# Transformer trunk with retention, gated convolutional feed-forward and dilated-window attention layers

A Trainium2 kernel in Tile, and a series of changes to it. Each change is traced through the code, then its result is given.

The kernel runs retention, a gated feed-forward layer, attention and a second feed-forward layer over 512 tokens, with the residual in four `x` tiles and the layer sums in four `m` tiles. Weights come by DMA into `raw` tiles; ScalarE and the DVE split each into `whi` and `wlo`, and `mm3` forms a product from three matmuls that add up in PSUM. PSUM's eight banks are shared out as two `tr`, four `mm` and two `po` slots. Python generators, stepped by `_weave` and `_take`, interleave the code of one stage with the projections of the next. Tile derives all semaphores and slot waits from which instruction reads or writes which tile.

## The inputs

The reference program's inputs, by name, type and shape:

~~~text
x: float32 [1, 512, 1024]
ret_w_in: float32 [1, 1024, 6144]
ret_w_out: float32 [1, 2048, 1024]
ret_gn_gain: float32 [1, 2048]
kv_norm: float32 [1024]
att_w_kv: float32 [1024, 6144]
att_w_q: float32 [1, 1024, 3072]
att_w_o: float32 [1, 1024, 1024]
norm_mix_pre: float32 [2, 1024]
norm_mix_post: float32 [2, 1024]
norm_ffn_pre: float32 [2, 1024]
norm_ffn_post: float32 [2, 1024]
ffn_w_up: float32 [2, 1024, 5632]
ffn_conv_w: float32 [2, 3, 2816]
ffn_conv_b: float32 [2, 2816]
ffn_w_down: float32 [2, 2816, 1024]
~~~

## The kernel

This version passes the check below.

~~~python
from contextlib import ExitStack
from itertools import chain
import numpy as np
import concourse.bass as bass
import concourse.tile as tile
from concourse import mybir
from concourse._compat import with_exitstack
F32 = mybir.dt.float32
F32R = mybir.dt.float32r
BF16 = mybir.dt.bfloat16
AF = mybir.ActivationFunctionType
ALU = mybir.AluOpType
PSUM = bass.MemoryType.PSUM
P = 128
SEQ = 512
D = 1024
NB = SEQ // P
KT = D // P
RET_HEADS = 4
HEADS = 16
HD = 64
FF = 2816
FT = FF // P
EPS = 1e-6
NEG = -1e30
def _tables():
    f32 = np.float32
    tok = np.arange(SEQ)
    inv = (f32(1.0) / np.power(f32(10000.0), np.linspace(0.0, 1.0, 128, dtype=f32), dtype=f32)).astype(f32)
    ang = (inv[:, None] * tok.astype(f32)[None, :]).astype(f32).astype(np.float64)
    rot = np.stack([np.cos(ang), np.sin(ang)], axis=1)
    lg = np.log((1.0 - 2.0 ** (-5.0 - np.arange(RET_HEADS))).astype(f32)).astype(f32).astype(np.float64)
    diff = tok[None, :] - tok[:P, None]
    dec = np.where(diff[None] >= 0, np.exp(np.maximum(diff, 0)[None] * lg[:, None, None]), 0.0) / 16.0
    q, k = np.arange(P)[:, None], np.arange(2 * P)[None, :]
    dist = q + P - k
    m1 = np.where((dist >= 0) & (dist <= P), 0.0, NEG)
    k = k[:, :P]
    m2 = np.where(k <= q, 0.0, NEG)
    m3 = np.where((k <= q) & (k % 4 == q % 4), 0.0, NEG)
    mask = np.concatenate([m1, m2, m3], axis=1)
    inv = np.power(f32(500000.0), -np.arange(0, 16, 2).astype(f32) / f32(16.0), dtype=f32)
    ang = (inv[:, None] * tok.astype(f32)[None, :]).astype(f32).astype(np.float64)
    rope = np.zeros((P, 2, SEQ))
    rope[:, 0] = 1.0
    for h in (0, HD):
        rope[h : h + 8, 0] = rope[h + 8 : h + 16, 0] = np.cos(ang)
        rope[h : h + 8, 1] = -np.sin(ang)
        rope[h + 8 : h + 16, 1] = np.sin(ang)
    ts = {"rot": rot, "dec": dec, "ident": np.eye(P), "mask": mask, "rope": rope}
    return {n: np.ascontiguousarray(t.astype(f32)) for n, t in ts.items()}
def _run(gen):
    for _ in gen:
        pass
def _take(gen, n):
    for _ in range(n):
        next(gen)
def _weave(gen, fill, per):
    due = 0.0
    for _ in gen:
        due += per
        while due >= 1:
            due -= 1
            next(fill, None)
@with_exitstack
def trunk(ctx: ExitStack, tc: tile.TileContext, a, out):
    nc = tc.nc
    const = ctx.enter_context(tc.tile_pool(name="const", bufs=1))
    wts = ctx.enter_context(tc.tile_pool(name="wts", bufs=1))
    norm = ctx.enter_context(tc.tile_pool(name="norm", bufs=1))
    small = ctx.enter_context(tc.tile_pool(name="small", bufs=6))
    ps = ctx.enter_context(tc.tile_pool(name="ps", bufs=2, space=PSUM))
    x = [const.tile([P, D], F32, name=f"x{b}", tag=f"x{b}") for b in range(NB)]
    m = [const.tile([P, D], F32, name=f"m{b}", tag=f"m{b}") for b in range(NB)]
    hi = const.tile([P, KT, SEQ], F32R, name="hT_hi")
    lo = const.tile([P, KT, SEQ], F32R, name="hT_lo")
    ident = const.tile([P, P], F32, name="ident")
    nc.sync.dma_start(out=x[0], in_=a["x"][0:P, :])
    nc.sync.dma_start(out=ident, in_=a["ident"])
    nhalf = const.tile([P, 1], F32, name="nhalf")
    nc.gpsimd.memset(nhalf, -0.5)
    blk = lambda b: slice(b * P, (b + 1) * P)
    half = lambda c: slice(c * 512, (c + 1) * 512)
    cols = [const.tile([P, P], F32, name=f"cols{l}", tag=f"cols{l}") for l in range(2)]
    def load_cols(l):
        rows = small.tile([P, P], F32, name="rows", tag="rows", bufs=1)
        nc.sync.dma_start(out=rows[0:66, :], in_=a["ffn_conv_w"][l].rearrange("i (f p) -> (i f) p", p=P))
        nc.sync.dma_start(out=rows[66:88, :], in_=a["ffn_conv_b"][l].rearrange("(f p) -> f p", p=P))
        n = 88
        if l == 0:
            nc.sync.dma_start(out=rows[88:104, :], in_=a["ret_gn_gain"][0].rearrange("(f p) -> f p", p=P))
            nc.sync.dma_start(out=rows[104:112, :], in_=a["kv_norm"].rearrange("(f p) -> f p", p=P))
            nc.sync.dma_start(out=rows[112:120, :], in_=a["norm_mix_pre"][1].rearrange("(f p) -> f p", p=P))
            n = 120
        pt = ps.tile([P, 512], F32, name="pt", tag="tr")
        nc.tensor.transpose(out=pt[:, 0:n], in_=rows[0:n, :], identity=ident[0:n, 0:n])
        nc.vector.tensor_copy(out=cols[l][:, 0:n], in_=pt[:, 0:n])
    def gain_rows(row):
        t = norm.tile([P, D], F32, name="gain", tag="gain", bufs=2)
        nc.sync.dma_start(out=t, in_=row.partition_broadcast(P))
        return t
    def fetch(src, gain=None):
        raw = wts.tile([P, D], F32, name="raw", tag="raw", bufs=RAW)
        dst = raw if len(src.shape) == 2 else raw.rearrange("p (k n) -> p k n", n=src.shape[2])
        nc.sync.dma_start(out=dst, in_=src)
        if gain is not None:
            nc.gpsimd.tensor_mul(out=dst, in0=dst, in1=gain.unsqueeze(2).broadcast_to(list(src.shape)))
        return raw
    def parts(raw):
        lo = wts.tile([P, D], F32R, name="wlo", tag="wlo", bufs=WB)
        hi = wts.tile([P, D], F32R, name="whi", tag="whi", bufs=WB)
        nc.scalar.copy(out=hi, in_=raw)
        nc.vector.tensor_sub(out=lo, in0=raw, in1=hi.bitcast(F32))
        return hi, lo
    def unit(src, gain=None):
        return parts(fetch(src, gain))
    RAW, WB = 3, 5
    def cols_of(w, n0, nt=1, k0=0):
        nk = D // (P * nt)
        return w[k0 : k0 + nk * P, n0 : n0 + nt * P].rearrange("(k p) n -> p k n", p=P)
    def cols_unit(w, n0, nt=1, k0=0, gain=None):
        return unit(cols_of(w, n0, nt, k0), gain)
    def split(src, hi, lo, scale=None):
        if scale is None:
            nc.scalar.copy(out=hi, in_=src)
            nc.vector.tensor_sub(out=lo, in0=src, in1=hi.bitcast(F32))
        else:
            nc.scalar.activation(hi, src, AF.Copy, scale=scale)
            nc.vector.scalar_tensor_tensor(
                out=lo, in0=src, scalar=scale, in1=hi.bitcast(F32), op0=ALU.mult, op1=ALU.subtract
            )
    def mm3(o, l, r, start, stop):
        nc.tensor.matmul(o, lhsT=l[0], rhs=r[0], start=start, stop=False)
        nc.tensor.matmul(o, lhsT=l[0], rhs=r[1], start=False, stop=False)
        nc.tensor.matmul(o, lhsT=l[1], rhs=r[0], start=False, stop=stop)
    def rstd(v, tag):
        r = small.tile([P, 1], F32, name="r_" + tag, tag="r_" + tag)
        nc.gpsimd.tensor_tensor(out=r, in0=v, in1=nhalf, op=ALU.pow)
        return r
    def squares(t, ss, c):
        junk = norm.tile([P, 512], BF16, name="junk", tag="junk", bufs=1)
        nc.scalar.activation(junk, t[:, half(c)], AF.Square, scale=D**-0.5, accum_out=ss[:, c : c + 1])
    def rms(ss):
        v = small.tile([P, 1], F32, name="v_rms", tag="v_rms")
        nc.gpsimd.tensor_scalar(
            out=v, in0=ss[:, 0:1], scalar1=ss[:, 1:2], scalar2=EPS, op0=ALU.add, op1=ALU.add
        )
        return rstd(v, "rms")
    def prenorm(b, gain):
        ss = small.tile([P, 2], F32, name="ss", tag="ss")
        for c in range(2):
            squares(x[b], ss, c)
        r = rms(ss)
        yield
        hs = []
        for c in range(2):
            h = norm.tile([P, 512], F32, name="h", tag="h", bufs=4)
            if gain is None:
                nc.vector.tensor_scalar(out=h, in0=x[b][:, half(c)], scalar1=r, scalar2=None, op0=ALU.mult)
            else:
                nc.vector.scalar_tensor_tensor(
                    out=h, in0=x[b][:, half(c)], scalar=r, in1=gain[:, half(c)], op0=ALU.mult, op1=ALU.mult
                )
            hs.append(h)
        yield
        for c in range(2):
            pt = ps.tile([P, 4, P], F32, name="pt", tag="tr")
            for j in range(4):
                nc.tensor.transpose(out=pt[:, j, :], in_=hs[c][:, blk(j)], identity=ident)
            split(pt, hi[:, c * 4 : c * 4 + 4, blk(b)], lo[:, c * 4 : c * 4 + 4, blk(b)])
    def accumulate(src, dst, first):
        if first:
            nc.scalar.copy(out=dst, in_=src)
        else:
            nc.vector.tensor_add(out=dst, in0=src, in1=dst)
    def contract(left, w, first, tag="po", after=None):
        for b in range(NB):
            for c in range(2):
                po = ps.tile([P, 512], F32, name="po", tag=tag, bufs=4 if tag == "mm" else 2)
                for j in range(len(w)):
                    mm3(po, left(j, b), (w[j][0][:, half(c)], w[j][1][:, half(c)]), j == 0, j == len(w) - 1)
                    if j < len(w) - 1:
                        yield
                accumulate(po, m[b][:, half(c)], first)
                if after is not None:
                    after(b, c)
                yield
    ordered = {mybir.EngineType.PE, mybir.EngineType.DVE, mybir.EngineType.Activation, mybir.EngineType.Pool}
    def finish(left, w, row, then, ahead=(), tag="po"):
        gain = gain_rows(row)
        ss, steps, raws, units = {}, {}, [], []
        def block(b):
            r = rs[b]
            for c in range(2):
                xs = x[b][:, half(c)]
                nc.vector.scalar_tensor_tensor(
                    out=xs, in0=m[b][:, half(c)], scalar=r, in1=xs, op0=ALU.mult, op1=ALU.add
                )
                if then is None:
                    nc.sync.dma_start(out=out[blk(b), half(c)], in_=xs)
            if then is not None:
                yield from then(b)
        rs = {}
        def after(b, c):
            if c == 0:
                ss[b] = small.tile([P, 2], F32, name="ss", tag="ss")
                steps[b] = block(b)
            mb = m[b][:, half(c)]
            squares(m[b], ss[b], c)
            nc.gpsimd.tensor_mul(out=mb, in0=mb, in1=gain[:, half(c)])
            if c == 0:
                if b >= 1:
                    next(steps[b - 1], None)
                if b >= 2:
                    next(steps[b - 2], None)
                if ahead and b in (1, 2):
                    raws.append(fetch(*ahead[b - 1]))
            else:
                rs[b] = rms(ss[b])
                if ahead and b == 1:
                    units.append(parts(raws[0]))
                if ahead and b == 2:
                    raws.append(fetch(*ahead[2]))
                if ahead and b == 3:
                    units.append(parts(raws[1]))
                if b >= 1:
                    next(steps[b - 1], None)
        _run(contract(left, w, False, tag, after))
        if ahead:
            units.append(parts(raws[2]))
        next(steps[NB - 1], None)
        def one():
            next(steps[NB - 2], None)
            units.append(unit(*ahead[3]))
            next(steps[NB - 1])
        return units, [one, lambda: next(steps[NB - 1], None)]
    def retention(pool, post, then, ahead):
        w_in, w_out = a["ret_w_in"][0], a["ret_w_out"][0]
        with pool as tmp:
            rot = tmp.tile([P, 2, SEQ], F32, name="rot", bufs=1)
            def proj_rows(n0, evac, by_block=False):
                pm = [ps.tile([P, 512], F32, name="pm", tag="mm", bufs=4) for _ in range(NB)]
                def part(u, w, b):
                    for j in range(2):
                        k = u * 2 + j
                        r = [t[:, half(j)] for t in w]
                        mm3(pm[b], (hi[:, k, blk(b)], lo[:, k, blk(b)]), r, k == 0, k == KT - 1)
                        yield
                load = lambda u: cols_unit(w_in, n0, nt=4, k0=u * 2 * P)
                if by_block:
                    w = [load(u) for u in range(4)]
                    for b in range(NB):
                        _run(prenorm(b, gpre))
                        for u in range(4):
                            yield from part(u, w[u], b)
                else:
                    for u in range(4):
                        w = load(u)
                        for b in range(NB):
                            yield from part(u, w, b)
                for b in range(NB):
                    evac(b, pm[b])
            def rotated(n0, name):
                t = tmp.tile([P, 2, SEQ], F32, name=name, tag=name, bufs=1)
                p = []
                for i in range(2):
                    pm = ps.tile([P, 512], F32, name="pm", tag="mm", bufs=4)
                    w = cols_unit(w_in, n0 + i * P)
                    for k in range(KT):
                        mm3(pm, [t[:, blk(k)] for t in w], (hi[:, k, :], lo[:, k, :]), k == 0, k == KT - 1)
                        yield
                    p.append(pm)
                u = [tmp.tile([P, SEQ], F32, name="t", tag="t", bufs=3) for _ in range(2)]
                for i in range(2):
                    nc.vector.tensor_mul(out=t[:, i, :], in0=p[i], in1=rot[:, 0, :])
                    nc.vector.tensor_mul(out=u[1 - i], in0=p[i], in1=rot[:, 1, :])
                nc.vector.tensor_sub(out=t[:, 0, :], in0=t[:, 0, :], in1=u[0])
                nc.vector.tensor_add(out=t[:, 1, :], in0=t[:, 1, :], in1=u[1])
                return t
            def project(h, res):
                g = [tmp.tile([P, 512], F32, name="g", tag="g", bufs=4) for _ in range(NB)]
                v = [[tmp.tile([P, 512], F32R, name=n, tag=n, bufs=4) for n in ("vh", "vl")] for _ in range(NB)]
                yield from proj_rows(
                    4 * D + h * 512, lambda b, p: nc.scalar.activation(g[b], p, AF.Silu), by_block=h == 0
                )
                if h == 0:
                    nc.sync.dma_start(out=rot, in_=a["rot"])
                    load_cols(0)
                    load_cols(1)
                q = yield from rotated(h * 256, "q")
                k = yield from rotated(D + h * 256, "k")
                yield from proj_rows(2 * D + h * 512, lambda b, p: split(p, *v[b]))
                res += [q, k, v, g]
            def attend(h, u_, q, k, v, g):
                tag = "po" if h < last else "mm"
                dec = tmp.tile([P, SEQ], F32, name="dec", tag="dec", bufs=1)
                nc.sync.dma_start(out=dec, in_=a["dec"][h])
                st = []
                for kb in range(NB):
                    n = SEQ - kb * P
                    s = ps.tile([P, 512], F32, name="s", tag=tag, bufs=4 if tag == "mm" else 2)
                    for j in range(2):
                        nc.tensor.matmul(
                            s[:, 0:n],
                            lhsT=k[:, j, kb * P : (kb + 1) * P],
                            rhs=q[:, j, kb * P :],
                            start=j == 0,
                            stop=j == 1,
                        )
                    t = tmp.tile([P, SEQ], F32, name="t", tag="t", bufs=3)
                    nc.vector.tensor_mul(out=t[:, 0:n], in0=s[:, 0:n], in1=dec[:, 0:n])
                    st.append([tmp.tile([P, n], F32R, name=f"s{c}{kb}", tag=f"s{c}{kb}", bufs=1) for c in "hl"])
                    split(t[:, 0:n], *st[kb])
                    yield
                if h < RET_HEADS - 1:
                    uh = tmp.tile([P, 4, SEQ], F32R, name="uh", tag="uh", bufs=1)
                    ul = tmp.tile([P, 4, SEQ], F32R, name="ul", tag="ul", bufs=1)
                else:
                    uh, ul = hi[:, 0:4, :], lo[:, 0:4, :]
                u_ += [uh, ul]
                us = []
                for b in range(NB):
                    y = ps.tile([P, 512], F32, name="y", tag=tag, bufs=4 if tag == "mm" else 2)
                    for kb in range(b + 1):
                        c = (b - kb) * P
                        mm3(y, [t[:, c : c + P] for t in st[kb]], v[kb], kb == 0, kb == b)
                    bn = small.tile([P, 6], F32, name="bn", tag="bn")
                    mv = small.tile([P, 2], F32, name="mv", tag="mv")
                    nc.vector.bn_stats(out=bn, in_=y)
                    nc.vector.bn_aggr(out=mv, in_=bn)
                    v_gn = small.tile([P, 1], F32, name="v_gn", tag="v_gn")
                    nc.vector.tensor_scalar(out=v_gn, in0=mv[:, 1:2], scalar1=EPS, scalar2=None, op0=ALU.add)
                    r = rstd(v_gn, "gn")
                    u = tmp.tile([P, 512], F32, name="u", tag="t", bufs=3)
                    nc.vector.scalar_tensor_tensor(
                        out=u, in0=y, scalar=mv[:, 0:1], in1=g[b], op0=ALU.subtract, op1=ALU.mult
                    )
                    nc.vector.tensor_scalar(out=u, in0=u, scalar1=r, scalar2=None, op0=ALU.mult)
                    us.append(u)
                    yield
                    if b > 0:
                        transposed(h, b - 1, us[b - 1], uh, ul)
                        yield
                yield
                transposed(h, NB - 1, us[NB - 1], uh, ul)
                yield
            def transposed(h, b, u, uh, ul):
                pt = ps.tile([P, 512], F32, name="pt", tag="tr")
                for j in range(4):
                    nc.tensor.transpose(out=pt[:, blk(j)], in_=u[:, blk(j)], identity=ident)
                for j in range(4):
                    gain = cols[0][:, 88 + h * 4 + j : 89 + h * 4 + j]
                    split(pt[:, blk(j)], uh[:, j, blk(b)], ul[:, j, blk(b)], gain)
            def out_weights(h):
                return [unit(w_out[(h * 4 + j) * P : (h * 4 + j + 1) * P, :]) for j in range(4)]
            def out_left(u):
                return lambda j, b: [t[:, j, blk(b)] for t in u]
            def project_out(h, u):
                yield from contract(out_left(u), out_weights(h), h == 0)
            gpre = gain_rows(a["norm_mix_pre"][0])
            for b in range(1, NB):
                nc.sync.dma_start(out=x[b], in_=a["x"][blk(b), :])
            last = RET_HEADS - 1
            cur, u = [], []
            _run(project(0, cur))
            for h in range(1, RET_HEADS):
                nxt, u = [], []
                fill = project(h, nxt)
                _weave(attend(h - 1, u, *cur), fill, 2.5)
                _run(fill)
                if h < last:
                    _run(project_out(h - 1, u))
                cur = nxt
            fill = project_out(last - 1, u)
            u = []
            _weave(attend(last, u, *cur), fill, 2)
            _run(fill)
            w = out_weights(last)
            return finish(out_left(u), w, post, then, ahead)
    def ffn_first(l):
        w_up = a["ffn_w_up"][l]
        return [(cols_of(w_up, f * P + g * FF),) for f in range(2) for g in range(2)]
    def ffn(l, pool, post, then, late, ahead=()):
        w_up, w_down = a["ffn_w_up"][l], a["ffn_w_down"][l]
        cw = lambda i, f: cols[l][:, i * FT + f : i * FT + f + 1]
        with pool as tmp:
            def up_mm(pm, w, s):
                for k in range(KT):
                    c = slice(k * P, (k + 1) * P)
                    mm3(pm[:, s], (w[0][:, c], w[1][:, c]), (hi[:, k, s], lo[:, k, s]), k == 0, k == KT - 1)
            def gated(f, pg, pv):
                t = tmp.tile([P, SEQ], F32, name="conv", tag="conv", bufs=2)
                nc.scalar.activation(t, pg, AF.Identity, bias=cw(3, f), scale=cw(2, f))
                for i in (1, 0):
                    d = 2 - i
                    nc.vector.scalar_tensor_tensor(
                        out=t[:, d:], in0=pg[:, : SEQ - d], scalar=cw(i, f), in1=t[:, d:], op0=ALU.mult, op1=ALU.add
                    )
                nc.scalar.activation(t, t, AF.Gelu_apprx_tanh)
                act = tmp.tile([P, SEQ], F32, name="act", tag="act", bufs=2)
                nc.vector.tensor_mul(out=act, in0=t, in1=pv)
                ah = tmp.tile([P, SEQ], F32R, name="ah", tag="ah", bufs=9)
                al = tmp.tile([P, SEQ], F32R, name="al", tag="al", bufs=9)
                split(act, ah, al)
                return ah, al
            def up(f):
                w = cols_unit(w_up, f * P), cols_unit(w_up, FF + f * P)
                pm = [ps.tile([P, 512], F32, name="pm", tag="mm", bufs=4) for _ in range(2)]
                for g in range(2):
                    up_mm(pm[g], w[g], slice(0, SEQ))
                return gated(f, *pm)
            def up_first(units, late):
                pm = [ps.tile([P, 512], F32, name="pm", tag="mm", bufs=4) for _ in range(4)]
                for i in range(4):
                    if i == 3:
                        late[1]()
                    up_mm(pm[i], units[i], slice(0, SEQ // 2))
                    if i == 0:
                        late[0]()
                for i in range(4):
                    up_mm(pm[i], units[i], slice(SEQ // 2, SEQ))
                return [gated(f, pm[2 * f], pm[2 * f + 1]) for f in range(2)]
            def down(fs, act):
                w = [unit(w_down[f * P : (f + 1) * P, :]) for f in fs]
                return lambda j, b: [t[:, blk(b)] for t in act[j]], w
            bounds = [0, *range(2, FT + 1, 4)]
            prev = None
            for n, (f0, f1) in enumerate(zip(bounds, bounds[1:])):
                act = up_first(*late) if n == 0 else [up(f) for f in range(f0, f1)]
                if prev is not None:
                    _run(contract(*down(*prev), n == 1))
                prev = (range(f0, f1), act)
            l, w = down(*prev)
            return finish(l, w, post, then, ahead)
    w_kv, w_q, w_o = a["att_w_kv"], a["att_w_q"][0], a["att_w_o"][0]
    g_kv, g_q = cols[0][:, 104:112], cols[0][:, 112:120]
    def att_first():
        return [
            (cols_of(w_kv, 0), g_kv),
            (cols_of(w_q, 0), g_q),
            *((cols_of(w_kv, 3 * D, 2, u * 512), g_kv[:, u * 4 : u * 4 + 4]) for u in range(2)),
        ]
    def attention(pool, post, then, late, ahead):
        def row_cols(t, rb):
            return t[:, rb * P : (rb + 1) * P] if rb < 4 else t[:, rb - 4 :: 4]
        with pool as tmp:
            rope = tmp.tile([P, 2, SEQ], F32, name="rope", bufs=1)
            nc.sync.dma_start(out=rope, in_=a["rope"])
            mask = tmp.tile([P, 512], F32, name="mask", bufs=1)
            nc.sync.dma_start(out=mask, in_=a["mask"])
            vtiles = [tmp.tile([P, 2, 192], F32, name=f"v{i}", tag=f"v{i}") for i in range(16)]
            for v in vtiles:
                nc.gpsimd.memset(v[:, :, HD : 2 * HD], 1.0)
            slots = [m[i // 2][:, half(i % 2)] for i in range(8)]
            swap = [i + 8 if i < 8 else i - 8 if i < 16 else i for i in range(32)]
            def values(qd, g, res, w=None):
                pm = [ps.tile([P, 2, 256], F32, name="pm", tag="mm", bufs=4) for _ in range(2)]
                n0 = 3 * D + g * D + qd * 256
                if w is None:
                    w = [cols_unit(w_kv, n0, nt=2, k0=u * 512, gain=g_kv[:, u * 4 : u * 4 + 4]) for u in range(2)]
                vs = []
                for rb in range(4):
                    for k in range(KT):
                        l = [row_cols(t[:, k, :], rb + (4 if g else 0)) for t in (hi, lo)]
                        r = [t[:, (k % 4) * 256 : (k % 4 + 1) * 256] for t in w[k // 4]]
                        first, end = k == 0 and rb % 2 == 0, k == KT - 1 and rb % 2 == 1
                        mm3(pm[rb // 2][:, rb % 2, :], l, r, first, end)
                        if k % 2 == 1 and k < KT - 1:
                            yield
                    if rb % 2 == 1:
                        for i in (rb - 1, rb):
                            v = vtiles[(4 + 4 * g if g else qd % 2 * 4) + i]
                            nc.scalar.copy(
                                out=v.rearrange("p h (s d) -> p h s d", s=3)[:, :, 0:3:2, :],
                                in_=pm[rb // 2][:, i % 2, :].rearrange("p (h s d) -> p h s d", h=2, s=2),
                            )
                            vs.append(v)
                    if rb == 3:
                        res.append(vs)
                    yield
            def rotated(w, n0, gain, res, halves=1, wu=None):
                pm = ps.tile([P, 512], F32, name="pm", tag="mm", bufs=4)
                if wu is None:
                    wu = cols_unit(w, n0, gain=gain)
                n = SEQ // halves
                for i in range(halves):
                    s = slice(i * n, i * n + n)
                    for k in range(KT):
                        mm3(pm[:, s], [t[:, blk(k)] for t in wu], (hi[:, k, s], lo[:, k, s]), k == 0, k == KT - 1)
                        if k < KT - 1:
                            yield
                    if i < halves - 1:
                        yield
                t = slots.pop(0)
                slots.append(t)
                u = tmp.tile([P, SEQ], F32, name="sh", tag="sh", bufs=1)
                nc.vector.stream_shuffle(out=u, in_=pm, mask=swap)
                nc.vector.tensor_mul(out=t, in0=pm, in1=rope[:, 0, :])
                nc.gpsimd.tensor_mul(out=u, in0=u, in1=rope[:, 1, :])
                nc.gpsimd.tensor_add(out=t, in0=t, in1=u)
                res.append(t)
                yield
            def keys_queries(hp, ks, qs):
                for w, gain, res in ((w_kv, g_kv, ks), (w_q, g_q, qs)):
                    for g in range(3):
                        yield from rotated(w, g * D + hp * P, gain, res)
            def heads(hp, ks, qs, vs, res):
                mst = small.tile([P, 16], F32, name="mst", tag="mst", bufs=2)
                order = [4, 5, 6, 7, 0, 1, 2, 3] if hp == HEADS // 2 - 1 else list(range(8))
                sc = {}
                for rb in range(8):
                    pm = ps.tile([P, 2, 256], F32, name="sc", tag="tr")
                    t = tmp.tile([P, 2, 256], F32, name="p", tag="p", bufs=8)
                    for h in range(2):
                        hs = slice(h * HD, (h + 1) * HD)
                        if rb < 4:
                            n = P if rb == 0 else 2 * P
                            k = ks[0][hs, rb * P + P - n : rb * P + P]
                            src, dst, mk = pm[:, h, 0:n], t[:, h, 0:n], mask[:, 2 * P - n : 2 * P]
                            nc.tensor.matmul(src, lhsT=row_cols(qs[0][hs, :], rb), rhs=k, start=True, stop=True)
                        else:
                            for g in (1, 2):
                                nc.tensor.matmul(
                                    pm[:, h, (g - 1) * P : g * P],
                                    lhsT=row_cols(qs[g][hs, :], rb),
                                    rhs=row_cols(ks[g][hs, :], rb),
                                    start=True,
                                    stop=True,
                                )
                            src, dst, mk = pm[:, h, :], t[:, h, :], mask[:, 256:512]
                        nc.vector.tensor_tensor_reduce(
                            out=dst,
                            in0=src,
                            in1=mk,
                            scale=1.0,
                            scalar=NEG,
                            op0=ALU.add,
                            op1=ALU.max,
                            accum_out=mst[:, rb * 2 + h : rb * 2 + h + 1],
                        )
                    sc[rb] = t
                    yield
                yield
                pst = [ps.tile([2, SEQ], F32, name="pst", tag="tr") for _ in range(2)]
                for rb in range(8):
                    o = row_cols(pst[rb // 4], rb)
                    nc.tensor.transpose(out=o, in_=mst[:, rb * 2 : rb * 2 + 2], identity=ident)
                mx = tmp.tile([2, SEQ], F32, name="mx", tag="rc", bufs=1)
                nc.vector.tensor_copy(out=mx, in_=pst[0])
                nc.vector.tensor_max(out=mx, in0=pst[1], in1=mx)
                yield
                yield
                pnb = ps.tile([P, 512], F32, name="pnb", tag="tr")
                for rb in range(8):
                    nc.tensor.transpose(
                        out=pnb[:, rb * 2 : rb * 2 + 2], in_=row_cols(mx, rb), identity=ident[0:2, 0:2]
                    )
                nb = small.tile([P, 16], F32, name="nb", tag="nb", bufs=2)
                nc.vector.tensor_scalar(out=nb, in0=pnb[:, 0:16], scalar1=-0.125, scalar2=None, op0=ALU.mult)
                yield
                yield
                po = [ps.tile([P, SEQ], F32, name="po", tag="po") for _ in range(2)]
                def weights(i, rb):
                    n = 128 if rb == 0 else 256
                    for h in range(2):
                        c = rb * 2 + h
                        nc.scalar.activation(
                            sc[rb][:, h, 0:n], sc[rb][:, h, 0:n], AF.Exp, bias=nb[:, c : c + 1], scale=0.125
                        )
                    kbs = [1] if rb == 0 else [0, 1]
                    pt = ps.tile([P, 2, 2, P], F32, name="pt", tag="tr")
                    for h in range(2):
                        for kb in kbs:
                            c = 0 if rb == 0 else kb * P
                            nc.tensor.transpose(out=pt[:, h, kb, :], in_=sc[rb][:, h, c : c + P], identity=ident)
                    pT = tmp.tile([P, 2, 2, P], F32, name="pT", tag="pT", bufs=2)
                    s = slice(kbs[0], 2)
                    if i % 2:
                        nc.scalar.copy(out=pT[:, :, s, :], in_=pt[:, :, s, :])
                    else:
                        nc.vector.tensor_copy(out=pT[:, :, s, :], in_=pt[:, :, s, :])
                    return pT, kbs
                def apply(i, rb, pT, kbs):
                    for h in range(2):
                        for kb in kbs:
                            v = vs[0][rb - 1 + kb] if rb < 4 else vs[1 + kb][rb - 4]
                            nc.tensor.matmul(
                                row_cols(po[h], rb),
                                lhsT=v[:, hp % 2, h * HD : h * HD + P],
                                rhs=pT[:, h, kb, :],
                                start=i == 0 and kb == kbs[0],
                                stop=i == 7 and kb == 1,
                            )
                prev = None
                for i, rb in enumerate(order):
                    w = weights(i, rb)
                    if prev is not None:
                        apply(*prev)
                    prev = (i, rb, *w)
                    yield
                apply(*prev)
                o = tmp.tile([P, SEQ], F32, name="o", tag="o", bufs=8)
                rc = tmp.tile([P, SEQ], F32, name="rc", tag="rc", bufs=1)
                for h in range(2):
                    s, d = slice(h * HD, h * HD + HD), slice(HD - h * HD, 2 * HD - h * HD)
                    nc.scalar.copy(out=rc[s, :], in_=po[h][d, :])
                for c in range(4):
                    nc.vector.reciprocal(out=rc[:, blk(c)], in_=rc[:, blk(c)])
                    for h in range(2):
                        s = slice(h * HD, h * HD + HD)
                        nc.vector.tensor_mul(out=o[s, blk(c)], in0=po[h][s, blk(c)], in1=rc[s, blk(c)])
                res.append(o)
                yield
            def outputs(c):
                js = range(c * 4, c * 4 + 4)
                w = [unit(w_o[blk(j), :]) for j in js]
                for j in js:
                    split(o[j], hi[:, j, :], lo[:, j, :])
                return lambda j, b: [t[:, c * 4 + j, blk(b)] for t in (hi, lo)], w
            def first_outputs():
                yield from contract(*outputs(0), True, tag="mm")
            last = HEADS // 2 - 1
            vs, kq, o = [[] for _ in range(4)], [([], []) for _ in range(last + 1)], []
            units, late = late
            ka = rotated(w_kv, 0, g_kv, kq[0][0], 2, units[0])
            qa = rotated(w_q, 0, g_q, kq[0][1], 2, units[1])
            _take(ka, 8)
            late[0]()
            _take(qa, 8)
            va = values(0, 0, vs[0], units[2:])
            _take(va, 4)
            late[1]()
            for gen, n in ((va, 4), (ka, 8), (qa, 8), (va, 8)):
                _take(gen, n)
            for g in (1, 2):
                _run(rotated(w_kv, g * D, g_kv, kq[0][0]))
                _run(rotated(w_q, g * D, g_q, kq[0][1]))
            wo = first_outputs()
            for hp in range(last + 1):
                att = heads(hp, *kq[hp], vs[hp // 2], o)
                if hp == last:
                    _weave(att, wo, 1)
                    _run(wo)
                    break
                fill = [keys_queries(hp + 1, *kq[hp + 1])]
                if hp % 2 == 0:
                    fill = [values(hp // 2, g, vs[hp // 2]) for g in (1, 2)] + fill
                elif hp < last:
                    fill.append(values(hp // 2 + 1, 0, vs[hp // 2 + 1]))
                fill = chain(*fill)
                _weave(att, fill, 3.6 if hp % 2 == 0 else 2.9)
                _run(fill)
                if hp == last - 1:
                    for _ in range(6):
                        next(wo)
            l, w = outputs(1)
            return finish(l, w, post, then, ahead, "mm")
    def pool(name, side):
        return tc.tile_pool(name=name, bufs=1, side=side, reuse_waits="tile")
    def pre(row):
        g = []
        def run(b):
            if not g:
                g.append(gain_rows(row))
            return prenorm(b, g[0])
        return run
    mix, ffn_ = a["norm_mix_post"], a["norm_ffn_post"]
    late = retention(pool("ret", "left"), mix[0], pre(a["norm_ffn_pre"][0]), ffn_first(0))
    late = ffn(0, pool("ffn0", "right"), ffn_[0], lambda b: prenorm(b, None), late, att_first())
    late = attention(pool("att", "left"), mix[1], pre(a["norm_ffn_pre"][1]), late, ffn_first(1))
    ffn(1, pool("ffn1", "right"), ffn_[1], None, late)
_INS = [
    "x",
    "ret_w_in",
    "ret_w_out",
    "ret_gn_gain",
    "kv_norm",
    "att_w_kv",
    "att_w_q",
    "att_w_o",
    "norm_mix_pre",
    "norm_mix_post",
    "norm_ffn_pre",
    "norm_ffn_post",
    "ffn_w_up",
    "ffn_conv_w",
    "ffn_conv_b",
    "ffn_w_down",
]
def kernel(**inputs):
    import concourse.bacc as bacc
    from concourse.bass_utils import run_bass_kernel_spmd
    nc = bacc.Bacc("TRN2", target_bir_lowering=False, num_devices=1)
    arrays, aps = {}, {}
    def add(name, t):
        arrays[f"in_{name}"] = t
        aps[name] = nc.dram_tensor(f"in_{name}", t.shape, mybir.dt.from_np(t.dtype), kind="ExternalInput").ap()
    for name in _INS:
        t = np.ascontiguousarray(inputs[name])
        add(name, t[0] if name == "x" else t)
    for name, t in _tables().items():
        add(name, t)
    out = nc.dram_tensor("out_0", (SEQ, D), F32, kind="ExternalOutput").ap()
    with tile.TileContext(nc) as tc:
        trunk(tc, aps, out)
    r = run_bass_kernel_spmd(nc, [arrays], core_ids=[0])
    return r.results[0]["out_0"].reshape(1, SEQ, D)
~~~

## The check

Each version is built for the chip and then run in the instruction-level simulator with its race detector on. The run must end, and the outputs must be finite and agree with the reference within bounds. A version can fail by a data race (a PSUM bank conflict among them), a semaphore race, a deadlock, NaN or inf, wrong values, a read of memory that it has not written, or a refusal by the build. The simulator fills memory that was never written with NaN and refuses most reads of bytes that still belong to an earlier tile. Tile gives a tile its slot at its first write; tiles of one tag take their slots in the order in which the code first writes them, while other ready work may be reordered; a deadlock over slots is found when the kernel is built.

## Change 1, to the kernel above

~~~diff
--- before.py
+++ after.py
@@ -527,10 +527,10 @@
                                     start=True,
                                     stop=True,
                                 )
-                            src, dst, mk = pm[:, h, :], t[:, h, :], mask[:, 256:512]
+                    for h in range(2):
                         nc.vector.tensor_tensor_reduce(
-                            out=dst,
-                            in0=src,
+                            out=t[:, h, 0:n],
+                            in0=pm[:, h, 0:n],
                             in1=mk,
                             scale=1.0,
                             scalar=NEG,
~~~

The change moves `tensor_tensor_reduce` in `heads` into a second loop over `h`, after both heads' score matmuls, and replaces `src` and `dst` by slices up to `n`. Two things are to be checked: whether `mk` and `n` name, for every `rb`, the mask columns and width of that row block, and whether the second head's `start=True` matmuls leave the first head's scores in `pm` intact.

For `rb` below 4 the kept line sets `mk` to `mask[:, 2 * P - n : 2 * P]`, with `n` 128 at `rb` 0 and 256 at 1 to 3. From `rb` 4 on, only the deleted line set `mk`, and nothing assigns `n` again. So `n` stays at the right 256, but `mk` stays at mask columns 0 to 255 where 256 to 511 belong. This second fault spoils scores only from `rb` 4; a conflict at `rb` 0 comes first.

`pm` holds 2 × 256 fp32 values per partition, one 2 KiB bank. Head 0's matmul takes its operands from partitions 0-63, head 1's from 64-127, and both write all 128 partitions of the bank. `start=True` clears bits, not data, so the flags spare head 0's scores.

In the kernel the DVE's read of head 0 separated the two writes. Now only PE queue order does. Matmuls in distinct row groups run concurrently, and the Trainium skill ("PSUM — Partial Sum Buffer") leaves it to software to keep two row tiles from writing one bank at the same time. The writes race.

Verdict: it fails with a data race.

Result: the version failed with a data race.

~~~text
PsumBankConflict: PSUM bank conflict (core 0): PE WRITE(sc_6313) and the earlier PE WRITE(sc_6313) both use PSUM bank 4, partitions 0-31, and nothing orders them: the earlier instruction is PE instruction #3819 and engine PE is only synchronized with PE instructions through #3722. PSUM collision: two Tensor Engine matmuls from different row tiles (stationary operands at SBUF partitions 0 and 64, tiling mode 64x128) write the same PSUM bank quadrant (partitions 0-127 and 0-127) without ordering. The PE array runs different row tiles of one tiling mode concurrently; on trn2 this is NRT error 1004 (PSUM_COLLISION) at 4 or more fp32 columns per matmul and silently wrong sums at 1-2 columns. Order the two with a semaphore wait, or put them on different banks. (neuron-cc's scheduler fences such pairs, in a pass concourse does not run; Tile serializes the accesses to each PSUM bank.)
[cut]
~~~

## Change 2, to the kernel above

~~~diff
--- before.py
+++ after.py
@@ -81,9 +81,9 @@
     nc.gpsimd.memset(nhalf, -0.5)
     blk = lambda b: slice(b * P, (b + 1) * P)
     half = lambda c: slice(c * 512, (c + 1) * 512)
-    cols = [const.tile([P, P], F32, name=f"cols{l}", tag=f"cols{l}") for l in range(2)]
+    cols = [const.tile([P, 120 - 32 * l], F32, name=f"cols{l}", tag=f"cols{l}") for l in range(2)]
     def load_cols(l):
-        rows = small.tile([P, P], F32, name="rows", tag="rows", bufs=1)
+        rows = wts.tile([P, D], F32, name="raw", tag="raw", bufs=RAW)[:, 0:P]
         nc.sync.dma_start(out=rows[0:66, :], in_=a["ffn_conv_w"][l].rearrange("i (f p) -> (i f) p", p=P))
         nc.sync.dma_start(out=rows[66:88, :], in_=a["ffn_conv_b"][l].rearrange("(f p) -> f p", p=P))
         n = 88
@@ -99,8 +99,11 @@
         t = norm.tile([P, D], F32, name="gain", tag="gain", bufs=2)
         nc.sync.dma_start(out=t, in_=row.partition_broadcast(P))
         return t
-    def fetch(src, gain=None):
-        raw = wts.tile([P, D], F32, name="raw", tag="raw", bufs=RAW)
+    def fetch(src, gain=None, pool=None):
+        if pool:
+            raw = pool.tile([P, D], F32, name="raw", tag="xraw", bufs=1)
+        else:
+            raw = wts.tile([P, D], F32, name="raw", tag="raw", bufs=RAW)
         dst = raw if len(src.shape) == 2 else raw.rearrange("p (k n) -> p k n", n=src.shape[2])
         nc.sync.dma_start(out=dst, in_=src)
         if gain is not None:
~~~

The change narrows `cols` to 120 and 88 columns, takes `rows` in `load_cols` from the `raw` tag of `wts`, and gives `fetch` an optional `pool`. Two things are to be checked: whether every column read from or written to `cols[0]` and `cols[1]` lies inside the narrower tiles, and whether `rows` can take and release a `raw` slot in code order among the weight fetches.

`load_cols` writes `cols[l][:, 0:n]` with `n` 120 for `l` 0 and 88 for `l` 1, and the new widths `120 - 32 * l` are 120 and 88. `cw(i, f)` reaches column 3 × 22 + 21 = 87 in either tile. The gain in `transposed` ends at column 103, `g_kv` at 111 and `g_q` at 119, all in `cols[0]`. Every access lies inside its tile.

In `project` at `h` 0 the `raw` tag is first written by four weight units, then by two `rows`, then by the fetches of `rotated`, over three slots. A weight's `raw` is released by the copy and subtraction in `parts`, whose four pairs fit the five `wlo` and `whi` slots. A `rows` is released by its PE transpose, which needs `ident` and one `tr` slot; the `tensor_copy` into `cols` frees that slot.

No release waits for a later `raw`. The DMAs fill 66 + 22 + 16 + 8 + 8 = 120 rows, or 66 + 22 = 88, exactly the rows transposed. Callers pass `fetch` at most two arguments, so its `pool` stays `None`.

Verdict: it passes the check.

Result: the version passed the check.

## Change 3, to the kernel above

~~~diff
--- before.py
+++ after.py
@@ -115,6 +115,7 @@
     def unit(src, gain=None):
         return parts(fetch(src, gain))
     RAW, WB = 3, 5
+    SCM = ()
     def cols_of(w, n0, nt=1, k0=0):
         nk = D // (P * nt)
         return w[k0 : k0 + nk * P, n0 : n0 + nt * P].rearrange("(k p) n -> p k n", p=P)
@@ -185,7 +186,8 @@
                 if after is not None:
                     after(b, c)
                 yield
-    ordered = {mybir.EngineType.PE, mybir.EngineType.DVE, mybir.EngineType.Activation, mybir.EngineType.Pool}
+    E = mybir.EngineType
+    ORD = {E.DVE}
     def finish(left, w, row, then, ahead=(), tag="po"):
         gain = gain_rows(row)
         ss, steps, raws, units = {}, {}, [], []
@@ -225,10 +227,11 @@
                     units.append(parts(raws[1]))
                 if b >= 1:
                     next(steps[b - 1], None)
-        _run(contract(left, w, False, tag, after))
-        if ahead:
-            units.append(parts(raws[2]))
-        next(steps[NB - 1], None)
+        with tc.manual_schedule(engines=ORD):
+            _run(contract(left, w, False, tag, after))
+            if ahead:
+                units.append(parts(raws[2]))
+            next(steps[NB - 1], None)
         def one():
             next(steps[NB - 2], None)
             units.append(unit(*ahead[3]))
@@ -411,12 +414,13 @@
                 return gated(f, *pm)
             def up_first(units, late):
                 pm = [ps.tile([P, 512], F32, name="pm", tag="mm", bufs=4) for _ in range(4)]
-                for i in range(4):
-                    if i == 3:
-                        late[1]()
-                    up_mm(pm[i], units[i], slice(0, SEQ // 2))
-                    if i == 0:
-                        late[0]()
+                with tc.manual_schedule(engines=ORD):
+                    for i in range(4):
+                        if i == 3:
+                            late[1]()
+                        up_mm(pm[i], units[i], slice(0, SEQ // 2))
+                        if i == 0:
+                            late[0]()
                 for i in range(4):
                     up_mm(pm[i], units[i], slice(SEQ // 2, SEQ))
                 return [gated(f, pm[2 * f], pm[2 * f + 1]) for f in range(2)]
@@ -509,15 +513,17 @@
                 order = [4, 5, 6, 7, 0, 1, 2, 3] if hp == HEADS // 2 - 1 else list(range(8))
                 sc = {}
                 for rb in range(8):
-                    pm = ps.tile([P, 2, 256], F32, name="sc", tag="tr")
+                    tg = "mm" if rb in SCM else "tr"
+                    pm = ps.tile([P, 2, 256], F32, name="sc", tag=tg, bufs=4 if tg == "mm" else 2)
                     t = tmp.tile([P, 2, 256], F32, name="p", tag="p", bufs=8)
+                    n = P if rb == 0 else 2 * P
+                    mk = mask[:, 2 * P - n : 2 * P] if rb < 4 else mask[:, 2 * P :]
                     for h in range(2):
                         hs = slice(h * HD, (h + 1) * HD)
                         if rb < 4:
-                            n = P if rb == 0 else 2 * P
                             k = ks[0][hs, rb * P + P - n : rb * P + P]
-                            src, dst, mk = pm[:, h, 0:n], t[:, h, 0:n], mask[:, 2 * P - n : 2 * P]
-                            nc.tensor.matmul(src, lhsT=row_cols(qs[0][hs, :], rb), rhs=k, start=True, stop=True)
+                            q = row_cols(qs[0][hs, :], rb)
+                            nc.tensor.matmul(pm[:, h, 0:n], lhsT=q, rhs=k, start=True, stop=True)
                         else:
                             for g in (1, 2):
                                 nc.tensor.matmul(
@@ -527,10 +533,10 @@
                                     start=True,
                                     stop=True,
                                 )
-                            src, dst, mk = pm[:, h, :], t[:, h, :], mask[:, 256:512]
+                    for h in range(2):
                         nc.vector.tensor_tensor_reduce(
-                            out=dst,
-                            in0=src,
+                            out=t[:, h, 0:n],
+                            in0=pm[:, h, 0:n],
                             in1=mk,
                             scale=1.0,
                             scalar=NEG,
@@ -624,12 +630,13 @@
             units, late = late
             ka = rotated(w_kv, 0, g_kv, kq[0][0], 2, units[0])
             qa = rotated(w_q, 0, g_q, kq[0][1], 2, units[1])
-            _take(ka, 8)
-            late[0]()
-            _take(qa, 8)
-            va = values(0, 0, vs[0], units[2:])
-            _take(va, 4)
-            late[1]()
+            with tc.manual_schedule(engines=ORD):
+                _take(ka, 8)
+                late[0]()
+                _take(qa, 8)
+                va = values(0, 0, vs[0], units[2:])
+                _take(va, 4)
+                late[1]()
             for gen, n in ((va, 4), (ka, 8), (qa, 8), (va, 8)):
                 _take(gen, n)
             for g in (1, 2):
~~~

The change puts parts of `finish`, `up_first` and `attention` under `tc.manual_schedule` for the DVE, and reworks the score loop of `heads` with `SCM`, `n` and `mk`. Two things are to be checked: whether the DVE's code order in those blocks never puts an instruction ahead of one its inputs or tile slots depend on, and whether `n`, `mk` and `tg` are right for every `rb`.

`ORD = {E.DVE}` binds only the DVE to code order. In `finish` the `mm3` calls of a `po` precede its `accumulate`, and `rs[b]` is set before `block(b)` is first stepped. The four units of `w` leave one of five `wlo` slots for `parts(raws[0])`; `parts(raws[1])` stands after the last matmul on `w`. `up_first` and `attention` step on the same generators. Each DVE instruction needs only earlier lines, so no circle forms.

`n` is 128 at `rb` 0 and 256 elsewhere, `mk` is `mask[:, 2 * P :]` from `rb` 4, and the empty `SCM` keeps `tg` at `"tr"` with two slots. These are right.

The reduce, however, now runs in a second loop over `h`. At `rb` 0 head 0's matmul reads partitions 0-63, head 1's 64-127, and both write all partitions of `pm`, one 2 KiB bank. No DVE read separates them; PE queue order alone does. Distinct row groups run concurrently, and the Trainium skill ("PSUM — Partial Sum Buffer") forbids two row tiles in one bank at once. The writes race.

Verdict: it fails with a data race.

Result: the version failed with a data race.

~~~text
PsumBankConflict: PSUM bank conflict (core 0): PE WRITE(sc_6325) and the earlier PE WRITE(sc_6325) both use PSUM bank 4, partitions 0-31, and nothing orders them: the earlier instruction is PE instruction #3819 and engine PE is only synchronized with PE instructions through #3722. PSUM collision: two Tensor Engine matmuls from different row tiles (stationary operands at SBUF partitions 0 and 64, tiling mode 64x128) write the same PSUM bank quadrant (partitions 0-127 and 0-127) without ordering. The PE array runs different row tiles of one tiling mode concurrently; on trn2 this is NRT error 1004 (PSUM_COLLISION) at 4 or more fp32 columns per matmul and silently wrong sums at 1-2 columns. Order the two with a semaphore wait, or put them on different banks. (neuron-cc's scheduler fences such pairs, in a pass concourse does not run; Tile serializes the accesses to each PSUM bank.)
[cut]
~~~

## Change 4, to the kernel above

~~~diff
--- before.py
+++ after.py
@@ -278,7 +278,7 @@
                 nc.vector.tensor_add(out=t[:, 1, :], in0=t[:, 1, :], in1=u[1])
                 return t
             def project(h, res):
-                g = [tmp.tile([P, 512], F32, name="g", tag="g", bufs=4) for _ in range(NB)]
+                g = [tmp.tile([P, 512], F32, name="g", tag="g", bufs=5) for _ in range(NB)]
                 v = [[tmp.tile([P, 512], F32R, name=n, tag=n, bufs=4) for n in ("vh", "vl")] for _ in range(NB)]
                 yield from proj_rows(
                     4 * D + h * 512, lambda b, p: nc.scalar.activation(g[b], p, AF.Silu), by_block=h == 0
@@ -292,13 +292,12 @@
                 yield from proj_rows(2 * D + h * 512, lambda b, p: split(p, *v[b]))
                 res += [q, k, v, g]
             def attend(h, u_, q, k, v, g):
-                tag = "po" if h < last else "mm"
                 dec = tmp.tile([P, SEQ], F32, name="dec", tag="dec", bufs=1)
                 nc.sync.dma_start(out=dec, in_=a["dec"][h])
                 st = []
                 for kb in range(NB):
                     n = SEQ - kb * P
-                    s = ps.tile([P, 512], F32, name="s", tag=tag, bufs=4 if tag == "mm" else 2)
+                    s = ps.tile([P, 512], F32, name="s", tag="mm", bufs=4)
                     for j in range(2):
                         nc.tensor.matmul(
                             s[:, 0:n],
@@ -320,7 +319,7 @@
                 u_ += [uh, ul]
                 us = []
                 for b in range(NB):
-                    y = ps.tile([P, 512], F32, name="y", tag=tag, bufs=4 if tag == "mm" else 2)
+                    y = ps.tile([P, 512], F32, name="y", tag="mm", bufs=4)
                     for kb in range(b + 1):
                         c = (b - kb) * P
                         mm3(y, [t[:, c : c + P] for t in st[kb]], v[kb], kb == 0, kb == b)
@@ -366,7 +365,7 @@
             for h in range(1, RET_HEADS):
                 nxt, u = [], []
                 fill = project(h, nxt)
-                _weave(attend(h - 1, u, *cur), fill, 2.5)
+                _weave(attend(h - 1, u, *cur), fill, 4)
                 _run(fill)
                 if h < last:
                     _run(project_out(h - 1, u))
~~~

The change puts all `s` and `y` tiles of `attend` under the tag `mm`, gives `g` five slots, and raises one `_weave` rate to 4. Two things are to be checked: whether `s` and `y` can always obtain an `mm` slot while `proj_rows` holds four `pm` tiles, and whether five `g` slots let `evac` release those `pm` tiles while `attend` still needs the earlier `g`.

`proj_rows` first writes its four `pm` within 8 of its 32 steps, so at four steps per step of `attend` they hold all four `mm` slots when the third `s` wants one. Their matmuls read no `s` or `y`, so they run through to `evac`. The `s` waits, but no circle forms.

The old head's `g` fill four of five slots. The fifth takes the new `g[0]`, which frees the slot of `pm[0]`. The remaining `s` and the first `y` pass through it, and that `y` releases the old `g[0]` for the next `evac`. This holds too.

The fifth slot costs space. In KiB per partition, pool `ret` holds `rot` 4, `q` and `k` 8, `t` 6, `g` 10, `vh` and `vl` 16, `dec` 2, the eight split score tiles 10, `uh` and `ul` 16: together 72. Already open are `const` 65.53, `wts` 52, `norm` 17 and `small` 2.06, tiles padded to 32 bytes: 136.59. Of 224 KiB, 16 are DMA scratch, so no more than 71.41 remain. The pool does not fit.

Verdict: the build refuses it.

Result: the version was refused by the build.

~~~text
ValueError: Not enough space for pool "ret" with 72 kb per partition, max_allocated=0 in MemoryType.SB. There was 71.25 kb per partition left
  Pool allocated at kernel.py:239
  line 704, in kernel: trunk(tc, aps, out)
~~~

## Change 5, to the kernel above

~~~diff
--- before.py
+++ after.py
@@ -185,7 +185,8 @@
                 if after is not None:
                     after(b, c)
                 yield
-    ordered = {mybir.EngineType.PE, mybir.EngineType.DVE, mybir.EngineType.Activation, mybir.EngineType.Pool}
+    E = mybir.EngineType
+    ORD = {E.DVE}
     def finish(left, w, row, then, ahead=(), tag="po"):
         gain = gain_rows(row)
         ss, steps, raws, units = {}, {}, [], []
@@ -411,12 +412,13 @@
                 return gated(f, *pm)
             def up_first(units, late):
                 pm = [ps.tile([P, 512], F32, name="pm", tag="mm", bufs=4) for _ in range(4)]
-                for i in range(4):
-                    if i == 3:
-                        late[1]()
-                    up_mm(pm[i], units[i], slice(0, SEQ // 2))
-                    if i == 0:
-                        late[0]()
+                with tc.manual_schedule(engines=ORD):
+                    for i in range(4):
+                        if i == 3:
+                            late[1]()
+                        up_mm(pm[i], units[i], slice(0, SEQ // 2))
+                        if i == 0:
+                            late[0]()
                 for i in range(4):
                     up_mm(pm[i], units[i], slice(SEQ // 2, SEQ))
                 return [gated(f, pm[2 * f], pm[2 * f + 1]) for f in range(2)]
@@ -527,10 +529,10 @@
                                     start=True,
                                     stop=True,
                                 )
-                            src, dst, mk = pm[:, h, :], t[:, h, :], mask[:, 256:512]
+                    for h in range(2):
                         nc.vector.tensor_tensor_reduce(
-                            out=dst,
-                            in0=src,
+                            out=t[:, h, 0:n],
+                            in0=pm[:, h, 0:n],
                             in1=mk,
                             scale=1.0,
                             scalar=NEG,
~~~

The change puts the first-half loop of `up_first` under `tc.manual_schedule` for the DVE, and moves `tensor_tensor_reduce` in `heads` into a second loop over `h`. Two things are to be checked: whether the DVE work of `late[0]` and `late[1]` can complete in code order with the slots it needs, and whether `mk` and `n` match the row block at every `rb`.

`late[0]` gives the DVE two subtractions in `split` for block 2, one in `parts` for the fourth unit and two `h` products for block 3; `late[1]` gives it two more subtractions. They need two `tr` slots, four `h` slots and a fourth of five `wlo` slots, and the matmuls that free the previous weights are earlier lines. The first-half `up_mm` calls read only blocks 0 and 1. Code order completes.

`n` is 128 at `rb` 0, then 256, and stays 256 from `rb` 4. `mk` loses its only assignment for `rb` 4 to 7 and keeps `mask[:, 0:256]`, the wrong columns. That fault touches scores only from `rb` 4.

At `rb` 0 a conflict comes first. Head 0's matmul reads partitions 0-63 and head 1's 64-127; both write every partition of `pm`, whose 2 × 256 fp32 values are one bank. The DVE read that stood between them now follows both, leaving PE queue order alone. Row groups run concurrently, which the Trainium skill ("PSUM — Partial Sum Buffer") rules out on one bank. The writes race.

Verdict: it fails with a data race.

Result: the version failed with a data race.

~~~text
PsumBankConflict: PSUM bank conflict (core 0): PE WRITE(sc_6316) and the earlier PE WRITE(sc_6316) both use PSUM bank 4, partitions 0-31, and nothing orders them: the earlier instruction is PE instruction #3819 and engine PE is only synchronized with PE instructions through #3722. PSUM collision: two Tensor Engine matmuls from different row tiles (stationary operands at SBUF partitions 0 and 64, tiling mode 64x128) write the same PSUM bank quadrant (partitions 0-127 and 0-127) without ordering. The PE array runs different row tiles of one tiling mode concurrently; on trn2 this is NRT error 1004 (PSUM_COLLISION) at 4 or more fp32 columns per matmul and silently wrong sums at 1-2 columns. Order the two with a semaphore wait, or put them on different banks. (neuron-cc's scheduler fences such pairs, in a pass concourse does not run; Tile serializes the accesses to each PSUM bank.)
[cut]
~~~
